# A change to a kernel

A Trainium2 kernel in raw Bass. Each change is traced through the code before it is run; then its result is given, and at the end why.

## The inputs

From the reference program:

~~~python
D_MODEL = 1024
BATCH = 1
SEQ = 256
DEPTH = 1
N_MIXERS = 2
N_ATTN_LAYERS = (DEPTH + N_MIXERS - 1) // N_MIXERS
N_FOURIER_LAYERS = DEPTH // N_MIXERS
N_DIFF_HEADS = 8
DIFF_HEAD_DIM = D_MODEL // N_DIFF_HEADS // 2
DIFF_V_DIM = 2 * DIFF_HEAD_DIM
Q_BLOCK = 128
N_FOURIER_GROUPS = 4
FOURIER_GROUP_DIM = D_MODEL // N_FOURIER_GROUPS
N_EXPERT_GROUPS = 4
EXPERTS_PER_GROUP = 4
N_EXPERTS = N_EXPERT_GROUPS * EXPERTS_PER_GROUP
EXPERT_TOP_K = 2
D_EXPERT = D_MODEL // 2
N_ADA = 6
ADA_INIT_SCALE = 0.5
EPS = 1e-6
N_ATTN_HEADS = 8
ATTN_HEAD_DIM = 64
KV_LATENT = 256
N_IDX_HEADS = 8
IDX_HEAD_DIM = 32
TOPK_MAX = 256
N_RWKV_HEADS = 8
RWKV_HEAD_DIM = 64
DECAY_LORA = 64
AAA_LORA = 64
GATE_LORA = 160
N_GROUPS = 4
EXPERTS_PER_GROUP_2 = 8
N_EXPERTS_2 = N_GROUPS * EXPERTS_PER_GROUP_2
D_EXPERT_2 = 512
TOP_K_EXPERTS = 2
NORM_EPS = 1e-6
GN_EPS = 64e-5
ATTN_W = N_ATTN_HEADS * ATTN_HEAD_DIM
RWKV_W = N_RWKV_HEADS * RWKV_HEAD_DIM
IDX_Q_W = N_IDX_HEADS * IDX_HEAD_DIM
def setup_inputs(seed=0):
    out = dict(first_inputs(seed))
    for name, value in second_inputs(seed + 1).items():
        if name != "x":
            out[name + "_2"] = value
    return out
def setup_inputs(seed=0):
    import zlib
    import numpy as np
    out = dict(_drawn_inputs(seed))
    spreads = {}
    factors = {'norm_mix': 6.666,
     'norm_ffn': 4.158,
     'attn_lam_q1': 3.155,
     'attn_lam_k1': 102.712,
     'attn_lam_q2': 6.639,
     'attn_lam_k2': 8.0,
     'attn_subln': 4.716,
     'router_group_b': 8.0,
     'router_expert_b': 7.964,
     'mix_norm_g_2': 4.313,
     'kv_norm_g_2': 28.621,
     'q_norm_g_2': 30.375,
     'k_norm_g_2': 32.938,
     'rwkv_w2_2': 5.41,
     'rwkv_a0_2': 7.459,
     'rwkv_k_k_2': 200.0,
     'rwkv_k_a_2': 8.0,
     'rwkv_ln_w_2': 200.0,
     'rwkv_ln_b_2': 197.439,
     'moe_norm_g_2': 14.388,
     'router_expert_bias_2': 32.474,
     'rwkv_w0_2': 2.686}
    for name, (base, spread) in spreads.items():
        noise = np.random.default_rng([zlib.crc32(name.encode()), seed]).standard_normal(out[name].shape)
        drawn = base * np.exp(spread * noise) if base else spread * noise
        out[name] = __import__('jax').numpy.asarray(drawn.astype(out[name].dtype))
    for name, factor in factors.items():
        out[name] = (out[name] * factor).astype(out[name].dtype)
    return out
~~~

## The kernel

This version passes the check below. Parts that the changes do not touch are left out, as marked.

~~~python
import math
from contextlib import ExitStack
import numpy as np
import concourse.bass as bass
from concourse import mybir
F32 = mybir.dt.float32
I32 = mybir.dt.int32
ALU = mybir.AluOpType
ACT = mybir.ActivationFunctionType
X = mybir.AxisListType.X
P = 128
S = 256
# ... lines 13 to 27 left out
    at, out = 0, {}
# ... lines 29 to 32 left out
def build(nc, inp, out, debug=None, until=99):
    ctx = ExitStack()
    with ctx:
# ... lines 36 to 38 left out
        def sem(name):
            if name not in sems:
                sems[name] = nc.alloc_semaphore(name)
            return sems[name]
# ... lines 43 to 62 left out
        side = sb("side", 2 * CELL)
# ... lines 64 to 71 left out
        before = sb("before", P)
# ... lines 73 to 79 left out
        small = sb("small", 64)
# ... lines 81 to 89 left out
        ps = [ctx.enter_context(nc.psum_tensor(f"ps{i}", [P, 512], F32)) for i in range(8)]
# ... lines 91 to 119 left out
        lam = small[:, 0:8]
# ... lines 121 to 237 left out
        def load_sqrt(act, col):
            act.activation(small[:, 16 + col:17 + col], ones[:, 0:1], ACT.Sqrt)
        def rms_scalar(act, n, scr, ready):
            for t in range(NT):
                act.wait_ge(sem(ready[0]), ready[1 + t])
                act.activation(scr[:, t * D:(t + 1) * D], x3[:, t, :], ACT.Square,
                               accum_out=small[:, 8 + t:9 + t]).then_inc(sem("ssq"), 1)
            act.wait_ge(sem("ms_done"), n + 1)
            act.activation(small[:, 12:14], small[:, 10:12], ACT.Sqrt).then_inc(sem("root"), 1)
        def rms_vector(v, n, out3, weight=None, name="xn_ready", perm=False):
            v.wait_ge(sem("ssq"), NT * (n + 1))
            v.tensor_scalar(small[:, 10:12], small[:, 8:10], 1.0 / D, EPS, ALU.mult, ALU.add).then_inc(
                sem("ms_done"), 1)
            v.wait_ge(sem("root"), n + 1)
            v_step(v.reciprocal(small[:, 14:16], small[:, 12:14]))
            for t in range(NT):
                if perm:
                    ins = v.tensor_scalar(out3[:, t, :].rearrange("p (c q) -> p c q", c=KC),
                                          x3[:, t, :].rearrange("p (q c) -> p c q", c=KC),
                                          small[:, 14 + t:15 + t], None, ALU.mult)
                elif weight is None:
                    ins = v.tensor_scalar(out3[:, t, :], x3[:, t, :], small[:, 14 + t:15 + t], None, ALU.mult)
                else:
                    ins = v.scalar_tensor_tensor(out3[:, t, :], x3[:, t, :], small[:, 14 + t:15 + t], weight,
# ... lines 262 to 438 left out
        def per_head(at, hs):
            return st_a[:, at:at + U].rearrange("p (t h) -> p t h", t=NT)[:, :, hs]
        def head_root(act, n, hs):
            act.wait_ge(sem("o_ms"), n + 1)
            act.activation(per_head(208, hs), per_head(224, hs), ACT.Sqrt).then_inc(sem("o_root"), 1)
        def norm_heads(v, n, hs):
            v.wait_ge(sem("o_sq"), U if n else U - 2)
            v.tensor_scalar(per_head(224, hs), per_head(128, hs), 1.0 / P, EPS, ALU.mult, ALU.add).then_inc(sem("o_ms"), 1)
            v.wait_ge(sem("o_root"), n + 1)
            v_step(v.reciprocal(per_head(240, hs), per_head(208, hs)))
            og = o_heads.rearrange("p (t h d) -> p t h d", t=NT, d=P)
            for t in range(NT):
                o_, r_ = og[:, t, hs, :], per_head(240, hs)[:, t, :]
# ... lines 452 to 1495 left out
        COUNTED = {
# ... lines 1497 to 1503 left out
            "prep_act": ("tanh", "sgl", "wa_out", "wa_out", "wa_out", "wa_out", "wa_out", "wa_out", "wa_out", "wa_out", "gate_out", "kk_root", "tok_out", "eP", "eN", "ePrev", "tok_out", "tok_out", "tok_out"),
            "prep_vec": ("kk_sq", "logdecay", "logprev", "rk_done", "tilde", "tilde", "tilde", "r_tilde", "bonus_done"),
        }
        def at(event, n=1):
            for names in COUNTED.values():
                if event in names:
                    return [i + 1 for i, x in enumerate(names) if x == event][n - 1]
            raise KeyError(event)
# ... lines 1512 to 1596 left out
        w_idx = small[:, 24:40]
        omm = small[:, 40:55]
# ... lines 1599 to 1985 left out
        v_tk, k_tk, b_tk, a_tk = [toks[:, i, :, :] for i in range(4)]
        tw = side[:, 4096:4352]
        sgl = side[:, 4352:4864].rearrange("p (c s) -> p c s", c=2)
        omka = small[:, 56:60]
# ... lines 1990 to 1992 left out
        if True:
# ... lines 1994 to 1997 left out
            def prepare_tensor(pe):
                p2_ready(pe, LORA)
                pe.wait_ge(sem("prep_act"), at("tanh", 1))
# ... lines 2001 to 2003 left out
                last.then_inc(sem("prep_psum"), 1)
# ... lines 2005 to 2007 left out
                last.then_inc(sem("prep_psum"), 1)
                pe.wait_ge(sem("prep_act"), at("sgl", 1))
# ... lines 2010 to 2015 left out
                last.then_inc(sem("prep_psum"), 1)
# ... lines 2017 to 2019 left out
                last.then_inc(sem("prep_psum"), 1)
                pe.wait_ge(sem("prep_act"), at("wa_out", 8))
# ... lines 2022 to 2025 left out
                    last.then_inc(sem("prep_psum"), 1)
# ... lines 2027 to 2037 left out
                pe.wait_ge(sem("prep_act"), at("kk_root", 1))
                for n in range(2):
                    last = pe.matmul(ps[6 + n][:, :], headones[:, :], t2_[:, n * 512:(n + 1) * 512], start=True, stop=True)
                last.then_inc(sem("prep_psum"), 1)
# ... lines 2042 to 2045 left out
                pe.wait_ge(sem("prep_act"), at("gate_out", 1))
                turn(2, bT_, 4, "b")
                pe.wait_ge(sem("prep_vec"), at("tilde", 3))
                pe.wait_ge(sem("prep_act"), at("tok_out", 1))
                turn(3, aT_, 0, "a")
            def prepare_scalar(act):
                act.wait_ge(sem("mixed_done"), 15)
                act.wait_ge(sem("sa_o"), 16)
                act.activation(tw[0:64, :], mixed[0:64, 12, :], ACT.Tanh).then_inc(sem("prep_act"), 1)
                act.activation(sgl, mixed[:, 13:15, :], ACT.Sigmoid).then_inc(sem("prep_act"), 1)
                act.wait_ge(sem("prep_psum"), at("w_psum", 1))
                for c in range(4):
                    act.activation(ch4(ePrev)[:, c, :], ps[c // 2][:, (c % 2) * S:(c % 2 + 1) * S], ACT.Sigmoid,
                                   bias=colB("rwkv_w0_2", c)).then_inc(sem("prep_act"), 1)
                act.wait_ge(sem("prep_psum"), at("a_psum", 1))
                for c in range(4):
                    act.activation(ch4(aa)[:, c, :], ps[2 + c // 2][:, (c % 2) * S:(c % 2 + 1) * S], ACT.Sigmoid,
                                   bias=colB("rwkv_a0_2", c)).then_inc(sem("prep_act"), 1)
                act.wait_ge(sem("prep_psum"), at("gate_psum", 1))
                for n in range(2):
                    last = act.activation(gg[:, n * 512:(n + 1) * 512], ps[4 + n][:, :], ACT.Copy)
                last.then_inc(sem("prep_act"), 1)
                act.wait_ge(sem("prep_psum"), at("kk_psum", 1))
                for n in range(2):
                    last = act.activation(bonus[:, n * 512:(n + 1) * 512], ps[6 + n][:, :], ACT.Sqrt)
                last.then_inc(sem("prep_act"), 1)
                act.wait_ge(sem("prep_psum"), at("tok_psum", 1))
                def tok(w, banks):
                    act.wait_ge(sem("prep_psum"), at("tok_psum", w + 1))
                    for t in range(NT):
                        last = act.activation(toks[:, w, t, :], ps[banks + t][:, :], ACT.Copy)
                    last.then_inc(sem("prep_act"), 1)
                tok(0, 0)
                act.wait_ge(sem("prep_vec"), at("logdecay", 1))
                act.activation(eP, LL, ACT.Exp).then_inc(sem("prep_act"), 1)
                act.activation(eN, LL, ACT.Exp, scale=-1.0).then_inc(sem("prep_act"), 1)
                act.wait_ge(sem("prep_vec"), at("logprev", 1))
                act.activation(ePrev, ePrev, ACT.Exp).then_inc(sem("prep_act"), 1)
# ... lines 2084 to 2089 left out
                tok(3, 0)
            def prepare_vector(v):
                v_step(v.tensor_scalar(omka, colB("rwkv_k_a_2", 0, 4), -1.0, 1.0, ALU.mult, ALU.add))
                for c in range(4):
                    ins = v.tensor_scalar(ch4(kk)[:, c, :], k_[:, c, :], colB("rwkv_k_k_2", c), None, ALU.mult)
                v_step(ins)
                v.tensor_tensor(t2_, kk, kk, ALU.mult).then_inc(sem("prep_vec"), 1)
                v.wait_ge(sem("prep_act"), at("wa_out", 4))
                v_step(v.tensor_scalar(ePrev, ePrev, -EXPM, None, ALU.mult))
                v.wait_ge(sem("scan_mask"), 1)
                v.tensor_tensor_scan(LL, t1, ePrev, 0.0, ALU.mult, ALU.add).then_inc(sem("prep_vec"), 1)
                v.wait_ge(sem("prep_vec"), at("logdecay", 1))
                v.tensor_tensor(ePrev, LL, ePrev, ALU.subtract).then_inc(sem("prep_vec"), 1)
                v.wait_ge(sem("prep_act"), at("wa_out", 8))
                for c in range(4):
                    ins = v.tensor_scalar(ch4(t1)[:, c, :], ch4(aa)[:, c, :], colB("rwkv_k_a_2", c), omka[:, c:c + 1],
                                          ALU.mult, ALU.add)
                v_step(ins)
                v_step(v.tensor_tensor(k_, k_, ch4(t1), ALU.mult))
                v.wait_ge(sem("prep_act"), at("kk_root", 1))
                v_step(v.tensor_scalar(bonus, bonus, 1e-12, None, ALU.max))
                v_step(v.reciprocal(bonus, bonus))
                v_step(v.tensor_tensor(kk, kk, bonus, ALU.mult))
                for c in range(4):
                    ins = v.scalar_tensor_tensor(ch4(t2_)[:, c, :], k_[:, c, :], colB("rwkv_r_k_2", c), r_[:, c, :],
                                                 ALU.mult, ALU.mult)
                ins.then_inc(sem("prep_vec"), 1)
                v.wait_ge(sem("prep_act"), at("eN", 1))
                v.tensor_tensor(ch4(kT_), k_, ch4(eN), ALU.mult).then_inc(sem("prep_vec"), 1)
                v_step(v.tensor_tensor(t1, kk, aa, ALU.mult))
                v.tensor_tensor(bT_, t1, eN, ALU.mult).then_inc(sem("prep_vec"), 1)
                v.wait_ge(sem("prep_act"), at("ePrev", 1))
                v.scalar_tensor_tensor(aT_, kk, -1.0, ePrev, ALU.mult, ALU.mult).then_inc(sem("prep_vec"), 1)
                v.wait_ge(sem("prep_act"), at("eP", 1))
                v_step(v.tensor_tensor(ch4(rT_), r_, ch4(eP), ALU.mult))
                v.tensor_copy(wC, ch4(eP).rearrange("p c (n i) -> p c n i", i=C)[:, :, :, C - 1]).then_inc(sem("prep_vec"), 1)
                v.wait_ge(sem("prep_psum"), at("bonus_psum", 1))
                for n in range(2):
                    ins = v.tensor_tensor(bonus[:, n * 512:(n + 1) * 512].rearrange("p (c s) -> p c s", c=2),
                                           ps[6 + n][:, :].rearrange("p (c s) -> p c s", c=2), v_[:, 2 * n:2 * n + 2, :], ALU.mult)
                ins.then_inc(sem("prep_vec"), 1)
        rbT = ring[:, 4 * CELL:4 * CELL + 2048].rearrange("p (u n) -> p u n", u=16)
        HT = ring[:, 4 * CELL + 2048:4 * CELL + 3072].rearrange("p (u n) -> p u n", u=8)
        Gs = acc[:, 0:1024].rearrange("p (t h d) -> p t h d", t=NT, h=8)
        Yv = acc[:, 1024:2048].rearrange("p (t h d) -> p t h d", t=NT, h=8)
        y_tok = acc[:, 2048:3072].rearrange("p (t h d) -> p t h d", t=NT, h=8)
        MT = side[:, 4096:6144].rearrange("p (q c d) -> p q c d", q=4, c=NC)
        NN = ring[:, c5:c5 + 2048].rearrange("p (q c d) -> p q c d", q=4, c=NC)
        SS = side[:, 2048:4096].rearrange("p (q c d) -> p q c d", q=4, c=NC)
        W2 = [acc[:, 4096 + i * 1024:4096 + (i + 1) * 1024] for i in range(2)]
        exp_v = [side[:, 6144 + i * 512:6144 + (i + 1) * 512] for i in range(2)]
        exp_g = [ring[:, c5 + 2048 + i * 256:c5 + 2048 + (i + 1) * 256] for i in range(2)]
        AKT = [ring[:, c5 + 2560 + i * 128:c5 + 2560 + (i + 1) * 128] for i in range(2)]
        RKT = [ring[:, c5 + 2816 + i * 128:c5 + 2816 + (i + 1) * 128] for i in range(2)]
        branch_w = [cell(i, 4, 1024) for i in range(2)]
        QA, QTA, QB, QTB, PTA, PTB, OTM, UH = range(8)
        if True:
            def mat(b, i, n=1):
                return W2[b][:, i * P:(i + n) * P]
            def inst(u):
                h, t = 2 * (u // 4) + u % 2, u // 2 % NT
                jo = (h % 2) * 64
                return h, t, slice(jo, jo + 64), h // 2, u % 2
            def recur_sync(sp):
                sp.wait_ge(sem("prep_act"), at("gate_out", 1))
                load_gates(sp, 3)
                for i, name in enumerate(("w_branch_attn_2", "w_branch_rwkv_2")):
                    sp.wait_ge(sem("side_gate"), 2 + 8 * (i + 1))
                    sp.dma_start(branch_w[i], inp[name][0].rearrange("(c p) n -> p c n", p=P)).then_inc(
                        sem(f"branch_loaded{i}"), 16)
            GATE_AFTER = (0, 7, 8)
            def gate_bank(i):
                return ps[(3, 3, 7)[i % 3]][:, P:2 * P]
            def recur_pool(pool):
                pool.wait_ge(sem("prep_act"), at("tok_out", 3))
                cm = chunk_of.unsqueeze(2).broadcast_to((P, 4, 64))
                for u in range(16):
                    h, t, js, q, b = inst(u)
                    if u >= 2:
                        pool.wait_ge(sem("i_maps"), u - 1)
# ... lines 2170 to 2176 stand in the diff
                    if u >= 2:
                        pe.wait_ge(sem("i_end"), u)
                    for i in range(3):
                        for w in (u, u + 1):
                            h, t, js, q, b = inst(w)
                            T = slice(t * P, (t + 1) * P)
                            left = (bT_, kT_, aT_)[i]
                            last = pe.matmul(ps[4 * b + i][:, 0:(S, S, P)[i]], ch4(left)[js, q, T],
                                             tl[js, 0:2, q, T] if i < 2 else ch4(bT_)[js, q, T], start=True, stop=True)
                            if i == 2:
                                last.then_inc(sem("i_prod"), 1)
                def maps(u):
                    pe.wait_ge(sem("i_gh"), 2 * u + 4)
                    pe.wait_ge(sem("i_spread"), u + 2)
                    for i in range(3):
                        for w in (u, u + 1):
                            h, t, js, q, b = inst(w)
                            hs = slice(h * 64, (h + 1) * 64)
                            left = (mat(b, UH)[:, 64:P], b_tk[:, t, hs], k_tk[:, t, hs])[i]
                            right = (exp_v[b][:, 0:S], exp_g[b], exp_v[b][:, S:2 * S])[i]
                            last = pe.matmul(ps[4 * b + 2][js, min(i, 1) * S:(min(i, 1) + 1) * S], left, right,
                                             start=(i < 2), stop=(i != 1))
                            if i == 2:
                                last.then_inc(sem("i_maps"), 1)
                def steps(u):
                    h, t, js, q, b = inst(u)
                    B = 4 * b
                    n = u // 2
                    hs = slice(h * 64, (h + 1) * 64)
                    def squares(k, Q, QT, both=True):
                        pe.wait_ge(sem(f"i_q{b}"), 4 * n + k)
                        last = pe.matmul(ps[B + 2][:, 0:P], mat(b, QT), mat(b, Q), start=True, stop=True)
                        if both:
                            last = pe.matmul(ps[B + 2][:, P:S], mat(b, Q), mat(b, QT), start=True, stop=True)
                        last.then_inc(sem(f"i_sq{b}"), 1)
                    def grow(k, Q, PT):
                        pe.wait_ge(sem(f"i_q{b}"), 4 * n + k)
                        pe.wait_ge(sem(f"i_pt{b}"), 4 * n + k - 1)
                        pe.matmul(ps[B + 1][:, 0:P], mat(b, Q), mat(b, PT), start=True, stop=True).then_inc(sem(f"i_gr{b}"), 1)
                    def level1():
                        squares(1, QA, QTA)
                    def level2():
                        squares(2, QB, QTB)
                        grow(2, QB, PTA)
                    def level3():
                        squares(3, QA, QTA, both=False)
                        grow(3, QA, PTB)
                        pe.wait_ge(sem("side_gate_out"), 2 + 3 * n + (1, 0)[b])
                        pe.matmul(ps[B + 3][:, 0:64], AKT[b], v_tk[:, t, hs], start=True, stop=True)
                        pe.matmul(ps[B + 3][:, 64:128], RKT[b], v_tk[:, t, hs], start=True, stop=True).then_inc(sem(f"i_u{b}"), 1)
                    def level4():
                        grow(4, QB, PTA)
# ... lines 2229 to 2236 stand in the diff
                    def correct():
                        pe.wait_ge(sem(f"i_off{b}"), 2 * n + 2)
                        pe.matmul(ps[B + 1][:, 0:P], mat(b, PTB), mat(b, QA), start=True, stop=True).then_inc(sem("i_sol"), 1)
                    def turned():
                        pe.wait_ge(sem("i_gh"), 2 * u + 1)
                        pe.matmul(ps[B][js, 0:P], mat(b, UH)[:, 64:P], ident[:, :], start=True, stop=True).then_inc(sem("i_sol"), 1)
                        if u % 2:
                            maps(u - 1)
                    return [lambda: None if u % 2 else start_(u), level1, level2, level3, level4, within, across, correct, turned]
                def gate_product(i):
                    m, t = 4 + i // NT, i % NT
                    if i % 8 == 0:
                        p2_ready(pe, GATE0 + m // 4)
                    if i % 3 == 0 and i:
                        pe.wait_ge(sem("side_gate_out"), 2 + i - 1)
                    if i % 3 == 2:
                        pe.wait_ge(sem("i_ud1"), i // 3 + 1)
                    for c in range(KC):
                        last = pe.matmul(gate_bank(i), p2(GATE0 + m // 4)[:, c, (m % 4) * P:(m % 4 + 1) * P],
                                         hT[:, c, t * P:(t + 1) * P], start=(c == 0), stop=(c == KC - 1))
                    last.then_inc(sem("side_gate"), 1)
                pe.wait_ge(sem("prep_vec"), at("r_tilde", 1))
                pe.wait_ge(sem("prep_vec"), at("bonus_done", 1))
                pe.wait_ge(sem("prep_act"), at("tok_out", 4))
                for pair in range(8):
                    for k, (fa, fb) in enumerate(zip(steps(2 * pair), steps(2 * pair + 1))):
                        fa()
                        fb()
                        if k in GATE_AFTER:
                            gate_product(3 * pair + GATE_AFTER.index(k))
            def recur_scalar(act):
                def steps(u):
                    h, t, js, q, b = inst(u)
                    B = 4 * b
                    def sq(n, dst):
                        def f():
                            act.wait_ge(sem(f"i_sq{b}"), 3 * (u // 2) + n)
                            k = 2 if n < 3 else 1
                            act.activation(mat(b, dst, k), ps[B + 2][:, 0:k * P], ACT.Copy).then_inc(sem(f"i_q{b}"), 1)
                        return f
                    def uh():
                        act.wait_ge(sem(f"i_u{b}"), u // 2 + 1)
                        act.activation(mat(b, UH)[:, 0:64], ps[B + 3][:, 0:64], ACT.Copy)
                        act.activation(Yv[:, t, h, :], ps[B + 3][:, 64:P], ACT.Copy).then_inc(sem(f"i_ud{b}"), 1)
                    def off():
                        act.wait_ge(sem(f"i_w{b}"), u // 2 + 1)
                        act.activation(mat(b, QA), ps[B + 2][:, 0:P], ACT.Copy).then_inc(sem(f"i_off{b}"), 1)
                    def turned():
                        act.wait_ge(sem("i_sol"), 4 * (u // 2) + 3 + u % 2)
                        act.activation(HT[js, 2 * q + t, :], ps[B][js, 0:P], ACT.Copy)
                    def nmap():
                        act.wait_ge(sem("i_maps"), u + 1)
                        act.wait_ge(sem("i_mdone"), u + 1)
                        act.activation(NN[js, q, 4 * t:4 * t + 4, :], ps[B + 2][js, S:2 * S].rearrange("p (c d) -> p c d", c=4),
                                       ACT.Copy).then_inc(sem("i_end"), 1)
                    return [sq(1, QB), sq(2, QA), sq(3, QB), uh, off, turned, nmap]
                act.wait_ge(sem("prep_vec"), at("bonus_done", 1))
                for c in range(4):
                    act.activation(ch4(bonus)[:, c, :], ch4(bonus)[:, c, :], ACT.Identity, bias=colB("rwkv_ln_b_2", c))
                def gate_sigmoid(i):
                    m, t = 4 + i // NT, i % NT
                    act.wait_ge(sem("side_gate"), 2 + i + 1)
                    act.activation(gates_sb[:, m // 4, m % 4, t, :], gate_bank(i), ACT.Sigmoid).then_inc(sem("side_gate_out"), 1)
                for pair in range(8):
                    for k, (fa, fb) in enumerate(zip(steps(2 * pair), steps(2 * pair + 1))):
                        if k in (0, 6):
                            gate_sigmoid(3 * pair + k // 6)
                        fa()
                        fb()
                    gate_sigmoid(3 * pair + 2)
            def recur_vector(v):
                def steps(u):
                    h, t, js, q, b = inst(u)
                    B = 4 * b
                    def first():
                        v.wait_ge(sem("i_prod"), u + 1)
                        v.tensor_tensor(mat(b, QTA), ps[B][:, P:S], M_16, ALU.mult)
                        v_step(v.tensor_tensor(mat(b, QA), ps[B + 2][:, 0:P], M_16L, ALU.mult))
                        v.tensor_tensor(mat(b, PTA), mat(b, QTA), ident[:, :], ALU.add).then_inc(sem(f"i_q{b}"), 1)
                    def second():
                        v.wait_ge(sem(f"i_q{b}"), 4 * (u // 2) + 1)
                        v.tensor_tensor(rbT[:, 2 * h + t, :], ps[B][:, 0:P], M_INCL, ALU.mult)
                        v.tensor_tensor(mat(b, OTM), ps[B][:, P:S], M_OFF, ALU.mult)
                        v.tensor_tensor(RKT[b], ps[B + 1][:, 0:P], M_INCL, ALU.mult)
                        v.tensor_tensor(AKT[b], ps[B + 1][:, P:S], M_STRICT, ALU.mult).then_inc(sem(f"i_pt{b}"), 1)
                    def grown(n, src, dst):
                        def f():
                            v.wait_ge(sem(f"i_gr{b}"), 3 * (u // 2) + n)
                            v.tensor_tensor(mat(b, dst), ps[B + 1][:, 0:P], mat(b, src), ALU.add).then_inc(sem(f"i_pt{b}"), 1)
                            v.wait_ge(sem(f"i_pt{b}"), 4 * (u // 2) + n + 1)
                        return f
                    def inner():
                        v.wait_ge(sem(f"i_z{b}"), u // 2 + 1)
                        v.tensor_copy(mat(b, QTA), ps[B][:, 0:P]).then_inc(sem(f"i_off{b}"), 1)
                    def sol():
                        v.wait_ge(sem("i_sol"), 4 * (u // 2) + 1 + u % 2)
                        v.tensor_tensor(mat(b, UH)[:, 64:P], ps[B + 1][:, 64:P], mat(b, QTA)[:, 64:P], ALU.add).then_inc(sem("i_gh"), 1)
                        v_step(v.tensor_tensor(Gs[:, t, h, :], ps[B + 1][:, 0:64], mat(b, QTA)[:, 0:64], ALU.add))
# ... lines 2335 to 2337 left out
                    def maps():
                        v.wait_ge(sem("i_maps"), u + 1)
                        v.tensor_tensor(MT[js, q, 4 * t:4 * t + 4, :], ps[B + 2][js, 0:S].rearrange("p (c d) -> p c d", c=4),
                                        ident[js, js].unsqueeze(1).broadcast_to((64, 4, 64)), ALU.add).then_inc(sem("i_mdone"), 1)
                    return [first, second, grown(1, PTA, PTB), grown(2, PTB, PTA), grown(3, PTA, PTB), inner, sol, maps]
# ... lines 2343 to 2348 left out
        st7 = small[:, 24:40]
# ... lines 2350 to 2634 left out
~~~

## The check

Each version is built for the chip and then run in the instruction-level simulator with its race detector on. The run must end, and the outputs must be finite and agree with the reference within bounds. A version can fail by a data race, a semaphore race, a deadlock, NaN or inf, wrong values, a read of memory that it has not written, or a refusal by the build. The simulator fills memory that was never written with NaN and refuses most reads of bytes that still belong to an earlier tile.

## Change 1, to the kernel above

~~~diff
--- before.py
+++ after.py
@@ -2170,7 +2170,7 @@
                     for i, src in enumerate((b_tk, v_tk)):
                         p_step(pool.tensor_tensor(exp_v[b][:, i * S:(i + 1) * S].rearrange("p (c d) -> p c d", c=4),
                                                   src[:, t, h * 64:(h + 1) * 64].unsqueeze(1).broadcast_to((P, 4, 64)), cm, ALU.mult))
-                    pool.memset(small[:, 60:61], 0.0).then_inc(sem("i_spread"), 1)
+                    pool.tensor_copy(mat(b, UH)[:, 64:P], a_tk[:, t, h * 64:(h + 1) * 64]).then_inc(sem("i_spread"), 1)
                     pool.wait_ge(sem("i_spread"), u + 1)
             def recur_tensor(pe):
                 def start_(u):
@@ -2229,8 +2229,8 @@
                     def within():
                         pe.wait_ge(sem(f"i_pt{b}"), 4 * n + 4)
                         pe.wait_ge(sem(f"i_ud{b}"), n + 1)
-                        pe.matmul(ps[B][:, 0:64], mat(b, PTB), mat(b, UH)[:, 0:64], start=True, stop=True)
-                        pe.matmul(ps[B][:, 64:P], mat(b, PTB), a_tk[:, t, hs], start=True, stop=True).then_inc(sem(f"i_z{b}"), 1)
+                        pe.wait_ge(sem("i_spread"), u + 1)
+                        pe.matmul(ps[B][:, 0:P], mat(b, PTB), mat(b, UH), start=True, stop=True).then_inc(sem(f"i_z{b}"), 1)
                     def across():
                         pe.wait_ge(sem(f"i_off{b}"), 2 * n + 1)
                         pe.matmul(ps[B + 2][:, 0:P], mat(b, OTM), mat(b, QTA), start=True, stop=True).then_inc(sem(f"i_w{b}"), 1)
~~~

### Trace

1. Hunk 1: `recur_pool` replaces `pool.memset(small[:, 60:61], 0.0)` with a `pool.tensor_copy` that reads `a_tk[:, t, h*64:(h+1)*64]` and writes `mat(b, UH)[:, 64:P]`; the increment of `i_spread` moves onto it. Hunk 2: `within` gains `pe.wait_ge(sem("i_spread"), u + 1)` and merges two matmuls into one, `ps[B][:, 0:P]`, moving operand `mat(b, UH)`, 128 columns.

2. Legality and shapes. `mat(b, UH)` is `W2[b][:, 896:1024]`, so its upper half has 64 columns, the same as the `a_tk` slice. `acc` and `toks` serve as SBUF operands elsewhere. GpSimd may read and write SBUF, and no PSUM operand is added. The matmul writes 128 columns of one bank with `start=True`, inside the 512-column limit. Left half is PTB against U, right half is PTB against a_tk, as before.

3. Does removing the memset lose a value? It wrote only `small[:, 60:61]`. The printed views of `small` stop at 60 (`omka = small[:, 56:60]`), so no printed reader uses that column. The count stays one `i_spread` increment per u.

4. WAR on reuse of UH's upper half. Pool at u=2 (b=0) waits `i_maps >= 1`. Instance 0's readers are `turned` (stationary) and `maps(0)` at i=0. The first `i_maps` increment rides on the i=2 matmul of w=0, later in PE order than those. The Trainium skill's TensorE page says matmuls start and complete in program order, so all reads precede the increment. At u=3 the wait is 2, instance 1's increment; at u=15 it is 14, instance 13's. The order holds throughout.

5. Pool write against the vector `sol` write at the same columns. Old `sol` of u-2 raised `i_gh`, `maps` waited `i_gh >= 2u+4`, then `i_maps`, then Pool. Forward: Pool raises `i_spread`, `within` waits u+1, `correct` raises `i_sol`, and `sol` waits for it before overwriting. Both directions are ordered.

6. Is there a cycle? `within(2)` needs `i_spread >= 3`, Pool u=2 needs `i_maps >= 1`, raised by `maps(0)` at the end of pair 0, whose `within` calls need only 1 and 2. For pair 7, `within(15)` needs 16, and Pool u=15 needs `i_maps >= 14`, from pair 6. No cycle appears.

7. The lower half: `uh` writes `mat(b, UH)[:, 0:64]` and the later ACT copy raises `i_ud{b}`; `within` keeps `i_ud{b} >= n+1`. ACT is a strict FIFO, and this wait is unchanged. Pool touches only 64:P, so the two writers are disjoint.

8. Who writes `a_tk` before Pool's first read? `v_tk, k_tk, b_tk, a_tk` are toks 0 to 3, so `a_tk` is `toks[:, 3]`. It is written by `tok(3, 0)`, the last call in `prepare_scalar`. Counting the `prep_act` tuple: tanh 1, sgl 2, wa_out 3 to 10, gate_out 11, kk_root 12, tok_out 13, eP 14, eN 15, ePrev 16, tok_out 17, 18, 19. `tok(3, 0)` ends with increment 19.

9. Pool's gate is `pool.wait_ge(sem("prep_act"), at("tok_out", 3))`, value 18. It covers every token array except that last one; `b_tk` and `v_tk` were all Pool read before. At u=0 there is no `i_maps` wait. Pool does two `tensor_tensor` spreads with their `p_step` waits, which concern Pool's own work, then the copy reads `a_tk[:, 0, 0:64]`. Nothing printed between 18 and that read waits for 19.

10. Does another path give the order? PE waits `at("tok_out", 4)` before pair 0, but Pool learns of PE only through `i_maps`, first waited on at u=2. Conversely, `tok(3, 0)` waits only on `prep_psum`, from `turn(3, aT_, 0, "a")`, which does not depend on Pool. So the ACT copies into `toks[:, 3, t, :]` and Pool's reads at u=0 and u=1 are unordered. From u=2 on, `i_maps >= 1` carries PE's wait for 19 to Pool.

11. Secondary question: the first Pool writes to UH columns at u=0,1 come before the old first writers, which waited for `bonus_done`. Which earlier instructions use `acc[:, 4992:5120]` and `acc[:, 6016:6144]` cannot be told without left-out lines, so this stays open and is not needed.

12. Weighing: slots, matmul merge and later trips are sound. The fault is the missing order between `tok(3, 0)` and Pool's read of `a_tk` at u=0 and u=1, present on every schedule as an unordered pair. Stale or NaN data depends on timing, since two Pool spreads run against two ACT copies; the race detector should meet the unordered pair first. A data race is forecast.

Verdict before the run: it fails with a data race (chance of passing: 4 in 100).

### Result

The version failed with a data race.

~~~text
RaceCondition: Single-core race (core 0)
READ(side) without proper synchronization with prior op WRITE(side) which is Activation instruction #312, but this READ is only synchronized with Activation instructions through #311.
Prior Instruction I-5660 : ACT Activation wait:S[prep_psum]>=9 out=[dt.float32@side_set+3072:[[8192, 128], [1, 512]]] in=[dt.float32@ps0_set:[[512, 128], [1, 512]], 0, 1, 0] func=ActivationFunctionType.Copy 
Current Instruction I-2802 :  PL TensorCopy wait:S[p_chain]>=34 out=[dt.float32@acc_set+5056:[[6144, 128], [1, 64]]] in=[dt.float32@side_set+3072:[[8192, 128], [1, 64]]]  update:S[i_spread]++1
~~~

## Trying a fix

Steps 8 to 10: `side_set+3072` is `toks[:, 3]`, written by Activation #312 in `tok(3, 0)`; Pool's gate of 18 covers only #311. Wait for `at("tok_out", 4)`, 19. Step 11's early UH write also lacks the vector order PE takes; `bonus_done` supplies it.

~~~diff
--- before.py
+++ after.py
@@ -2162,5 +2162,6 @@
                 return ps[(3, 3, 7)[i % 3]][:, P:2 * P]
             def recur_pool(pool):
-                pool.wait_ge(sem("prep_act"), at("tok_out", 3))
+                pool.wait_ge(sem("prep_act"), at("tok_out", 4))
+                pool.wait_ge(sem("prep_vec"), at("bonus_done", 1))
                 cm = chunk_of.unsqueeze(2).broadcast_to((P, 4, 64))
                 for u in range(16):
~~~

Increment 19 follows both ACT copies into `a_tk`, so every Pool read is ordered. The wait for 9 on `prep_vec` puts the first UH writes after the vector preparation, as PE's were. Both counts are the last in their printed tuples, and no printed step towards them waits for `recur_pool`, so a deadlock is unlikely. What remains is an owner of those `acc` columns, or a later user of `a_tk`'s bytes, in left-out lines. Chance of passing: 90 in 100.

The patched version passed the check.

The run confirms that the reported race is gone; it was not run on a chip. The patch cures it but adds more order than that race needs: both spreads of u=0 now wait for 19 and for `bonus_done`, though neither reads `a_tk`. The latter guards a guess about `acc` owners in left-out lines and was not tested alone. "as PE's were" is wrong: PE writes no UH; vector's `sol` first wrote that half.

## Why change 1 failed

The deciding rule is from the Trainium skill's architecture overview: the engines run in parallel and synchronize only through semaphores, and unsynced access to the same memory is a real hazard. Before the change `within` on PE read `a_tk`, behind `at("tok_out", 4)`; Pool's token reads were `b_tk` and `v_tk`, for which 18 sufficed. A chip could therefore read stale `a_tk`; whether its timing would expose it was not run.

The trace in hindsight. Steps 8 to 10 decided it and hold. Step 4's list of instance 0's readers is incomplete: after hunk 2 the merged matmul in `within` also reads `mat(b, UH)[:, 64:P]`; it precedes `turned` in PE order, so the step's conclusion stands. Step 10's claim that `tok(3, 0)` "does not depend on Pool" leans on left-out lines: `turn(3, ...)` follows `tilde`, which follows a `scan_mask` wait whose producer is not printed. This does not affect the finding, since nothing printed makes Pool wait for 19. The patched version keeps the merged matmul and the Pool copy, so its run bears out under the simulator the slot reuse and cycle checks of steps 4 to 6. Step 11's doubt about early writes to `acc` raised no report in the patched version, where both new waits delay those writes; the run does not tell whether the doubt was real, and for the failing version it stays open.

To carry over. When a read moves to another engine, check that its waits, directly or through another engine's waits, reach the counter value of the read buffer's last writer, on the first trips especially, where the loop's reuse waits do not yet apply.
